# A change to a kernel

A Trainium2 kernel in raw Bass. Each change is traced through the code before it is run; then its result is given, and at the end why.

## The inputs

From the reference program:

~~~python
D_MODEL = 1024
BATCH = 1
SEQ = 256
DEPTH = 2
CHUNK = 64
D_MIX = D_MODEL
HEAD_DIM = 64
LRU_WIDTH = D_MIX // 4
LRU_BLOCKS = 4
LRU_BLOCK_W = LRU_WIDTH // LRU_BLOCKS
LRU_CONV = 4
LRU_C = 8.0
SWA_HEADS = (D_MIX // 4) // HEAD_DIM
SWA_KV_HEADS = 2
SWA_GROUP = SWA_HEADS // SWA_KV_HEADS
SWA_WINDOW = 128
SWA_WIN_CHUNKS = SWA_WINDOW // CHUNK
DIFF_HEADS = (D_MIX // 2) // (2 * HEAD_DIM)
DIFF_VDIM = 2 * HEAD_DIM
Q_BLOCK = 128
REL_BUCKETS = 32
REL_MAX_DIST = 128
N_BIAS_HEADS = SWA_HEADS + DIFF_HEADS
D_FF = 2816
EPS = 1e-6
NEG_INF = -1e30
IN_SPLITS = (
    LRU_WIDTH,
    LRU_WIDTH,
    SWA_HEADS * HEAD_DIM,
    SWA_KV_HEADS * HEAD_DIM,
    SWA_KV_HEADS * HEAD_DIM,
    DIFF_HEADS * 2 * HEAD_DIM,
    DIFF_HEADS * 2 * HEAD_DIM,
    DIFF_HEADS * DIFF_VDIM,
)
D_IN = sum(IN_SPLITS)
IN_OFFSETS = tuple(int(v) for v in np.cumsum(IN_SPLITS)[:-1])
kernel_name = 'hybrid_parallel_heads_streaming_encoder'
~~~

The reference program's inputs, by name, type and shape:

~~~text
x: float32 [1, 256, 1024]
rel_bias: float32 [32, 8]
ffn1_norm_pre: float32 [2, 1024]
ffn1_norm_post: float32 [2, 1024]
ffn1_w_gate: float32 [2, 1024, 2816]
ffn1_w_up: float32 [2, 1024, 2816]
ffn1_w_down: float32 [2, 2816, 1024]
mix_norm_pre: float32 [2, 1024]
mix_norm_post: float32 [2, 1024]
w_in: float32 [2, 1024, 2560]
w_out: float32 [2, 1024, 1024]
lru_conv_w: float32 [2, 4, 256]
lru_conv_b: float32 [2, 256]
lru_w_a: float32 [2, 4, 64, 64]
lru_b_a: float32 [2, 256]
lru_w_x: float32 [2, 4, 64, 64]
lru_b_x: float32 [2, 256]
lru_lambda: float32 [2, 256]
swa_sinks: float32 [2, 4]
diff_lambda_q1: float32 [2, 64]
diff_lambda_k1: float32 [2, 64]
diff_lambda_q2: float32 [2, 64]
diff_lambda_k2: float32 [2, 64]
diff_head_gain: float32 [2, 4, 128]
ffn2_norm_pre: float32 [2, 1024]
ffn2_norm_post: float32 [2, 1024]
ffn2_w_gate: float32 [2, 1024, 2816]
ffn2_w_up: float32 [2, 1024, 2816]
ffn2_w_down: float32 [2, 2816, 1024]
~~~

## The kernel

This version passes the check below. Parts that the changes do not touch are left out, as marked.

~~~python
import math
from contextlib import ExitStack
import numpy as np
import concourse.bass as bass
from concourse import mybir
F32 = mybir.dt.float32
F32R = mybir.dt.float32r
I32 = mybir.dt.int32
ALU = mybir.AluOpType
ACT = mybir.ActivationFunctionType
AX = mybir.AxisListType.X
P = 128
L, S, D, FF = 2, 256, 1024, 2816
NT = S // P
KT = D // P
PAIRS = FF // (2 * P)
UC = 2 * P
HD = 64
HALF = D // 2
EPS = 1e-6
SCALE = HD ** -0.5
NEG = -1e30
RING = 5
LAG = 2
FFN_ORDER = []
# ... lines 26 to 29 left out
TAIL = tuple(range(PAIRS - 1 - LAG, PAIRS))
FFN_ORDER += [("down", pair_) for pair_ in TAIL]
FFN_UNITS = len(FFN_ORDER)
assert FFN_UNITS == 3 * PAIRS
LRU_X, LRU_G, SWQ, SWKV, DQ, DK, DV = "lru_x", "lru_g", "swq", "swkv", "dq", "dk", "dv"
COLUMN = {LRU_X: 0, LRU_G: 256, SWQ: 512, SWKV: 768, DQ: 1024, DK: 1536, DV: 2048}
IN_ORDER = ((DV, 0), (DV, 1), (DQ, 0), (DK, 0), (DQ, 1), (DK, 1), (LRU_X, 0), (SWQ, 0), (SWKV, 0), (LRU_G, 0))
IN_UNITS = len(IN_ORDER)
U_DQ0, U_DK0, U_DQ1, U_DK1, U_LRU_X, U_SWQ, U_SWKV, U_LRU_G = range(2, 10)
OUT_KT = (4, 6, 0, 2)
OUT_A, OUT_B, OUT_LRU, OUT_SWA = range(4)
OUT_UNITS = len(OUT_KT)
MIX_UNITS = IN_UNITS + OUT_UNITS
LAYER_UNITS = 2 * FFN_UNITS + MIX_UNITS
ALL_UNITS = L * LAYER_UNITS
STAGES = 3 * L
JOBS = 3
JOB_A, JOB_B, JOB_SWA = 0, 1, 2
JOB_KT = (4, 6, 2)
SHIFTS = 384
PC_CONV = 0
PC_CB, PC_BA, PC_BX, PC_LAM = 8, 10, 12, 14
PC_N = 16
N_PARAMS = 4 + 2 + 4 + 4 + 3
POOL_LINKS = 8
GELU_C = math.sqrt(2.0 / math.pi)
POST, PRE = 0, 1
def stage_unit(s, n):
    l, part = divmod(s, 3)
    return l * LAYER_UNITS + (0, FFN_UNITS, FFN_UNITS + MIX_UNITS)[part] + n
def ffn_unit(s, kind, pair):
    return stage_unit(s, FFN_ORDER.index((kind, pair)))
def last_unit(s):
    return stage_unit(s, (MIX_UNITS if s % 3 == 1 else FFN_UNITS) - 1)
def ffn_number(s):
    return 2 * (s // 3) + (1 if s % 3 == 2 else 0)
def pair_number(s, i):
    return ffn_number(s) * (PAIRS - 1) + i - 1
def hid_number(s, i):
    return ffn_number(s) * PAIRS + i
def apart_number(l, u, t):
    within = 2 * (u - U_DQ0) + t if u <= U_SWKV else 2 * (U_SWKV - U_DQ0) + 1 + t
    return l * (2 * (IN_UNITS - 2) - 1) + within
def quarter(s, t, h):
    return 4 * s + 2 * t + h
def root_number(s, t, kind):
    if s == 0:
        return t
    return 4 * s - 2 + (t if s == STAGES else 2 * t + kind)
class Chain:
    def __init__(self, eng, sem):
        self.eng, self.sem, self.n = eng, sem, 0
    def link(self, ins):
        self.n += 1
        ins.then_inc(self.sem, 1)
        self.eng.wait_ge(self.sem, self.n)
def program(nc, a, consts, out):
    ctx = ExitStack()
    with ctx:
        def sb(name, shape, dt=F32):
            return ctx.enter_context(nc.sbuf_tensor(name, shape, dt))
        def sem(name):
            return ctx.enter_context(nc.semaphore(name))
        ring_base = (nc.sbuf_base + 31) // 32 * 32
        raw = sb("raw", [P, RING, 2048])
        wlo = nc.alloc_sbuf_tensor_at("wlo", [P, RING, 2048], F32R, offset=ring_base)
        whi = sb("whi", [P, RING, 2048], F32R)
# ... lines 97 to 127 left out
        pool_tmp = sb("pool_tmp", [P, 2, S])
        onehot, vec, table = prob[0:32, 0:SHIFTS], prob[0:8, 512:512 + SHIFTS], prob[0:32, 1000:1008]
        tile_small = up_small
        ss = sb("ss", [P, 2, 2, 2])
# ... lines 132 to 137 left out
        nw = sb("nw", [P, 4, 4])
        sm = sb("sm", [P, 16, 8])
        UP = ctx.enter_context(nc.psum_tensor("UP", [P, 2048], F32))
        Y = ctx.enter_context(nc.psum_tensor("Y", [P, 2048], F32))
        shifts = nc.dram_tensor("shift_rows", [8, SHIFTS], F32, kind="Internal").ap()
        scratch = nc.dram_tensor("shift_scratch", [8, P, SHIFTS], F32, kind="Internal").ap()
        x_loaded = [sem(f"x_loaded{t}") for t in range(NT)]
        consts_loaded, ident_loaded = sem("consts_loaded"), sem("ident_loaded")
        vec_done, vec_copied, vec_stored, vec_spread, shifted_loaded = (
            sem(n) for n in ("vec_done", "vec_copied", "vec_stored", "vec_spread", "shifted_loaded"))
        bias_ready = sem("bias_ready")
        raw_loaded = [sem(f"raw_loaded{i}") for i in range(RING)]
        hi_ready, lo_ready, unit_used = sem("hi_ready"), sem("lo_ready"), sem("unit_used")
        pre_loaded, post_loaded, params_loaded = sem("pre_loaded"), sem("post_loaded"), sem("params_loaded")
        y_banks, y_squared, y_weighed = sem("y_banks"), sem("y_squared"), sem("y_weighed")
        x_half, x_squared = sem("x_half"), sem("x_squared")
        root_base, root_ready = sem("root_base"), sem("root_ready")
        xs_ready, xs_turned, xT_hi, xT_lo = sem("xs_ready"), sem("xs_turned"), sem("xT_hi"), sem("xT_lo")
        tok_first, tok_tanh, tok_hid, tok_turned = (sem(n) for n in ("tok_first", "tok_tanh", "tok_hid", "tok_turned"))
        gate_low, up_low = sem("gate_low"), sem("up_low")
        gate_sum, up_sum = sem("gate_sum"), sem("up_sum")
        gate_tanh, swished = sem("gate_tanh"), sem("swished")
        hid_ready, hid_hi, hid_lo = sem("hid_ready"), sem("hid_hi"), sem("hid_lo")
        first_tile, tile_low, tile_sum, tile_copied = (sem(n) for n in ("first_tile", "tile_low", "tile_sum", "tile_copied"))
        scores_done, logits_ready = sem("scores_done"), sem("logits_ready")
# ... lines 163 to 167 left out
        conv_ready, gates_done, gates_tanh = sem("conv_ready"), sem("gates_done"), sem("gates_tanh")
        decay_tanh, decay_sqrt = sem("decay_tanh"), sem("decay_sqrt")
        g_squared, g_cubed, g_tanh, lru_ready = sem("g_squared"), sem("g_cubed"), sem("g_tanh"), sem("lru_ready")
        dve_order, pool_order, out_done = sem("dve_order"), sem("pool_order"), sem("out_done")
        pad_zero, eps_set = sem("pad_zero"), sem("eps_set")
        block = ctx.enter_context(nc.Block())
        def cols(k, w):
            return w[:, k % RING, :].rearrange("p (k n) -> p k n", k=KT)
        def rows(k, w):
            return w[:, k % RING, :].rearrange("p (k n) -> p k n", k=2)
        def bank(ps, b, lo=0, hi=512):
            return ps[:, 512 * b + lo:512 * b + hi]
        def feature_half(h):
            return slice(HALF * h, HALF * h + HALF)
        def hidden(i):
            r = i % 4
            return yT[:, 2 * r:2 * r + 2, :, :]
        def wait_y_bank(eng, s, b):
            if b < 2 * NT - 1:
                eng.wait_ge(y_banks, s * (2 * NT - 1) + b + 1)
            else:
                eng.wait_ge(unit_used, last_unit(s) + 1)
        def wait_tile_read(eng, l, u, t):
            eng.wait_ge(tile_sum, apart_number(l, u, t) + 1)
        def wait_values_copied(eng, l, n):
            eng.wait_ge(tile_copied, 5 * l + n)
# ... lines 194 to 197 left out
        def maps_hi(t):
            return t[:, 0:1024].rearrange("p (m s) -> p m s", m=4)
        def maps_lo(t):
            return t[:, 1024:1536].rearrange("p (m s) -> p m s", m=4)
        SCORE_BANKS = (bank(Y, 0), bank(Y, 1), bank(Y, 2), bank(Y, 3))
        TURN_HI = (bank(UP, 2), bank(UP, 2), UP[:, 0:1024])
        TURN_LO = (bank(UP, 3), bank(UP, 3), bank(UP, 2))
        VALUES = (bank(UP, 2), bank(UP, 2), bank(UP, 0))
        OUT_TURNED = (bank(UP, 3), bank(UP, 1), bank(UP, 3))
        GATES = (bank(UP, 3), bank(UP, 0))
        @block.sync
        def _(sp):
            def row(t, l):
                return t[l:l + 1, :].rearrange("a n -> (a n)").partition_broadcast(P)
            def load(k, dst, src):
                if k >= RING:
                    sp.wait_ge(unit_used, k - RING + 1)
                sp.dma_start(dst, src).then_inc(raw_loaded[k % RING], 16)
            def load_cols(k, w, l, col):
                load(k, cols(k, raw), w[l].rearrange("(k p) n -> p k n", p=P)[:, :, col:col + UC])
            def load_rows(k, w, l, kt):
                load(k, rows(k, raw), w[l, kt * P:(kt + 2) * P, :].rearrange("(k p) n -> p k n", p=P))
            def load_pre(s):
                if s:
                    sp.wait_ge(xs_ready, quarter(s - 1, 1, 1) + 1)
                l, part = divmod(s, 3)
                sp.dma_start(gains[:, 0, :], row(a[("ffn1_norm_pre", "mix_norm_pre", "ffn2_norm_pre")[part]], l)).then_inc(pre_loaded, 16)
            def load_post(s):
                if s:
                    sp.wait_ge(y_weighed, 4 * s)
                l, part = divmod(s, 3)
                sp.dma_start(gains[:, 1, :], row(a[("ffn1_norm_post", "mix_norm_post", "ffn2_norm_post")[part]], l)).then_inc(post_loaded, 16)
            def ffn(s, first=0):
                l, part = divmod(s, 3)
                wg, wu, wd = (a[("ffn1_w_" if part == 0 else "ffn2_w_") + n] for n in ("gate", "up", "down"))
                for n, (kind, i) in enumerate(FFN_ORDER):
                    k = stage_unit(s, n)
                    if n >= first:
                        if kind == "down":
                            load_rows(k, wd, l, 2 * i)
                        else:
                            load_cols(k, wg if kind == "gate" else wu, l, i * UC)
                    if n == 9:
                        load_post(s)
                    if n == 12 and s + 1 < STAGES:
                        load_pre(s + 1)
            def mixer(s):
                l = s // 3
                for u, (kind, part) in enumerate(IN_ORDER):
                    load_cols(stage_unit(s, u), a["w_in"], l, COLUMN[kind] + UC * part)
                    if u == 7:
                        load_post(s)
                    if u == 8:
                        load_pre(s + 1)
                for n, kt in enumerate(OUT_KT):
                    load_rows(stage_unit(s, IN_UNITS + n), a["w_out"], l, kt)
            sp.dma_start(x[:, 0, :], a["x"][0, 0:P, :]).then_inc(x_loaded[0], 16)
            sp.dma_start(ident[:, :], consts["ident"][:, :]).then_inc(ident_loaded, 16)
            load_pre(0)
            load_cols(0, a["ffn1_w_gate"], 0, 0)
            sp.dma_start(x[:, 1, :], a["x"][0, P:2 * P, :]).then_inc(x_loaded[1], 16)
            for s in range(STAGES):
                if s % 3 == 1:
                    mixer(s)
                else:
                    ffn(s, 1 if s == 0 else 0)
            for t in range(NT):
                for h in range(2):
                    sp.wait_ge(x_half, quarter(STAGES - 1, t, h) + 1)
                    sp.dma_start(out[0, t * P:(t + 1) * P, feature_half(h)], x[:, t, feature_half(h)]).then_inc(out_done, 16)
            sp.wait_ge(out_done, 16 * 2 * NT)
        @block.gpsimd
        def _(pool):
            G = nc.gpsimd
            def row(t, l):
                return t[l:l + 1, :].rearrange("a n -> (a n)").partition_broadcast(P)
            def small_parameters(l):
                if l:
                    pool.wait_ge(x_half, quarter(3 * l - 2, 1, 1) + 1)
                pool.wait_ge(pad_zero, 1)
                for i, name in enumerate(("lru_conv_b", "lru_b_a", "lru_b_x", "lru_lambda")):
                    pool.dma_start(par[:, PC_CB + 2 * i:PC_CB + 2 * i + 2].unsqueeze(2),
                                   a[name].rearrange("l (t p) -> l p t", p=P)[l:l + 1].rearrange("a p t -> p t a"),
                                   allow_slow_non_contiguous=True).then_inc(params_loaded, 16)
                for t in range(2):
                    pool.dma_start(par[:, PC_CONV + 4 * t:PC_CONV + 4 * t + 4].unsqueeze(2),
                                   a["lru_conv_w"][l:l + 1, :, t * P:(t + 1) * P].rearrange("a j p -> p j a"),
                                   allow_slow_non_contiguous=True).then_inc(params_loaded, 16)
                for i, name in enumerate(("lru_w_a", "lru_w_x")):
                    for h in range(2):
# ... lines 288 to 293 left out
                pool.dma_start(laminit[:, :], row(consts["laminit"], l)).then_inc(params_loaded, 16)
            pool.dma_start(onehot[:, :], consts["onehot"][:, :]).then_inc(consts_loaded, 16)
            pool.dma_start(table[:, :], a["rel_bias"][:, :]).then_inc(consts_loaded, 16)
            pool.wait_ge(vec_copied, 1)
            pool.dma_start(shifts[:, :], vec[:, :]).then_inc(vec_stored, 16)
            pool.wait_ge(hi_ready, 8)
            small_parameters(0)
            pool.wait_ge(hi_ready, 12)
            pool.wait_ge(vec_stored, 16)
            pool.dma_start(scratch[:, :, :], shifts[:, :].unsqueeze(1).to_broadcast([8, P, SHIFTS])).then_inc(vec_spread, 16)
            pool.wait_ge(vec_spread, 16)
            pool.dma_start(bias[:, :, :], bass.AP(scratch.tensor, P - 1, [[SHIFTS - 1, P], [P * SHIFTS, 8], [1, S]]))\
# ... lines 306 to 317 left out
                def per_tile(c, step=1):
                    return par[:, c:c + step + 1:step].unsqueeze(2).to_broadcast([P, 2, S])
# ... lines 320 to 328 left out
        def _(pe):
            def unit_ready(k):
                pe.wait_ge(hi_ready, k + 1)
                pe.wait_ge(lo_ready, k + 1)
            def keep_clock(n):
                for _ in range(n):
                    nc.tensor.matmul(bank(UP, 3, 0, P), ident[:, :], ident[:, :], start=True, stop=True)
            def feature_tile(dst, k, c):
                h, o = cols(k, whi), cols(k, wlo)
                for kt in range(KT):
                    nc.tensor.matmul(dst[:, 0:2 * S], h[:, kt, c:c + P], xT[:, kt, :, :].rearrange("p h s -> p (h s)"),
                                     start=kt == 0, stop=False, skip_group_check=True)
                    mm = nc.tensor.matmul(dst[:, S:2 * S], o[:, kt, c:c + P], xT[:, kt, 0, :],
                                          start=False, stop=kt == KT - 1, skip_group_check=True)
                return mm
            def token_rows(k, parts, t, b, first, last):
                h, o = rows(k, whi), rows(k, wlo)
                for n, (act_hi, act_lo) in enumerate(parts):
                    for stat, mov, start, stop in ((act_hi, h, first and n == 0, False), (act_hi, o, False, False),
                                                   (act_lo, h, False, last and n == len(parts) - 1)):
                        mm = nc.tensor.matmul(bank(Y, 2 * t + b), stat[:, t * P:(t + 1) * P],
                                              mov[:, n, 512 * b:512 * b + 512], start=start, stop=stop)
                return mm
            def both_banks(k, parts, t, first=False):
                h, o = rows(k, whi), rows(k, wlo)
                for n, (act_hi, act_lo) in enumerate(parts):
                    for stat, mov, start in ((act_hi, h, first and n == 0), (act_hi, o, False), (act_lo, h, False)):
                        for b in range(2):
                            mm = nc.tensor.matmul(bank(Y, 2 * t + b), stat[:, t * P:(t + 1) * P],
                                                  mov[:, n, 512 * b:512 * b + 512], start=start, stop=False)
                return mm
            def turn(s, t, h):
                pe.wait_ge(xs_ready, quarter(s, t, h) + 1)
                for kt in range(4 * h, 4 * h + 4):
                    tr = nc.tensor.transpose(UP[:, 1024 * t + P * kt:1024 * t + P * kt + P],
                                             xs[:, t, kt * P:(kt + 1) * P], ident[:, :])
                tr.then_inc(xs_turned, 1)
            def token_units(s, t, first_signal):
                units = stage_unit(s, 0), stage_unit(s, 1)
                tok = slice(t * P, t * P + P)
                for n, k in enumerate(units):
                    unit_ready(k)
                    for kt in range(KT):
                        if n == 0 and kt % 4 == 0:
                            pe.wait_ge(xT_hi, quarter(s, t, kt // 4) + 1)
                        dst = bank(Y, 2 * t + n, 0, UC)
                        nc.tensor.matmul(dst, xT[:, kt, 0, tok], cols(k, whi)[:, kt, :], start=kt == 0, stop=False)
                        nc.tensor.matmul(dst, xT[:, kt, 0, tok], cols(k, wlo)[:, kt, :], start=False, stop=False)
                for n, k in enumerate(units):
                    for kt in range(KT):
                        if n == 0 and kt % 4 == 0:
                            pe.wait_ge(xT_lo, quarter(s, t, kt // 4) + 1)
                        mm = nc.tensor.matmul(bank(Y, 2 * t + n, 0, UC), xT[:, kt, 1, tok], cols(k, whi)[:, kt, :],
                                              start=False, stop=kt == KT - 1)
                    mm.then_inc(unit_used if t else first_signal, 1)
            def enter(s, first_signal, turned_parts):
                for h in range(turned_parts, 2):
                    turn(s, 0, h)
                token_units(s, 0, first_signal)
                if s:
                    pe.wait_ge(x_half, quarter(s - 1, 1, 0) + 1)
                    keep_clock(3)
                    pe.wait_ge(x_squared, quarter(s, 1, 1) + 1)
                    keep_clock(3)
                for h in range(2):
                    turn(s, 1, h)
                token_units(s, 1, first_signal)
            def ffn(s):
                f = ffn_number(s)
                def hidden_parts(i):
                    return [(hidden(i)[:, n, 0, :], hidden(i)[:, n, 1, :]) for n in range(2)]
                def hidden_ready(i):
                    pe.wait_ge(hid_lo, hid_number(s, i) + 1)
                def gate_unit(i):
                    k = ffn_unit(s, "gate", i)
                    if i > 1:
                        pe.wait_ge(gate_sum, pair_number(s, i - 1) + 1)
                    unit_ready(k)
                    feature_tile(bank(UP, 0), k, 0)
                    feature_tile(bank(UP, 1), k, P).then_inc(unit_used, 1)
                def up_unit(i):
                    k = ffn_unit(s, "up", i)
                    if i > 1:
                        pe.wait_ge(up_sum, pair_number(s, i - 1) + 1)
                    unit_ready(k)
                    feature_tile(bank(UP, 2), k, 0)
                    feature_tile(bank(UP, 3), k, P).then_inc(unit_used, 1)
                def turn_first_pair():
                    for t in range(NT):
                        pe.wait_ge(tok_hid, 2 * f + t + 1)
                        for c in range(2):
                            tr = nc.tensor.transpose(bank(Y, 0, S * c + P * t, S * c + P * t + P),
                                                     hid[:, t, c * P:(c + 1) * P], ident[:, :])
                    tr.then_inc(tok_turned, 1)
                pe.wait_ge(xT_lo, quarter(s, 1, 1) + 1)
                gate_unit(1)
                turn_first_pair()
                up_unit(1)
                for i in range(2, PAIRS):
                    gate_unit(i)
                    up_unit(i)
                    if i < PAIRS - 1:
                        k = ffn_unit(s, "down", i - LAG)
                        unit_ready(k)
                        hidden_ready(i - LAG)
                        both_banks(k, hidden_parts(i - LAG), 0, i == LAG)
                        both_banks(k, hidden_parts(i - LAG), 1, i == LAG).then_inc(unit_used, 1)
                for i in TAIL:
                    k = ffn_unit(s, "down", i)
                    unit_ready(k)
                    hidden_ready(i)
                    if i < TAIL[-1]:
                        both_banks(k, hidden_parts(i), 0)
                    else:
                        for b in range(2):
                            token_rows(k, hidden_parts(i), 0, b, False, True).then_inc(y_banks, 1)
                for i in TAIL:
                    k = ffn_unit(s, "down", i)
                    if i < TAIL[-1]:
                        both_banks(k, hidden_parts(i), 1).then_inc(unit_used, 1)
                    else:
                        token_rows(k, hidden_parts(i), 1, 0, False, True).then_inc(y_banks, 1)
                        if s + 1 < STAGES:
                            turn(s + 1, 0, 0)
                        token_rows(k, hidden_parts(i), 1, 1, False, True).then_inc(unit_used, 1)
            def scores(l, j):
                u = {JOB_A: U_DK0, JOB_B: U_DK1, JOB_SWA: U_SWKV}[j]
# ... lines 456 to 472 left out
            def turned_weights(j):
                return logit if j == JOB_SWA else prob
# ... lines 475 to 504 left out
            def turn_output(l, j):
                pe.wait_ge(att_ready, l * JOBS + j + 1)
                for t in range(NT):
                    for f in range(2):
                        tr = nc.tensor.transpose(OUT_TURNED[j][:, (2 * f + t) * P:(2 * f + t) * P + P], att[:, 2 * t + f, :],
                                                 ident[:, :])
                tr.then_inc(attT_done, 1)
# ... lines 512 to 520 left out
            def mixer(s):
# ... lines 522 to 542 left out
                def out_unit(n):
                    return stage_unit(s, IN_UNITS + n)
                def mixed(n):
                    kt = OUT_KT[n]
                    return [(yT[:, kt + i, 0, :], yT[:, kt + i, 1, :]) for i in range(2)]
                def out_ready(n, order):
                    unit_ready(out_unit(n))
                    pe.wait_ge(mix_lo, l * OUT_UNITS + order)
# ... lines 551 to 579 left out
                out_ready(OUT_A, 1)
                both_banks(out_unit(OUT_A), mixed(OUT_A), 0, True)
                wait_tile_read(pe, l, U_LRU_G, 1)
                turn_output(l, JOB_B)
                both_banks(out_unit(OUT_A), mixed(OUT_A), 1, True).then_inc(unit_used, 1)
                out_ready(OUT_B, 2)
                pe.wait_ge(gates_tanh, 2 * l + 2)
# ... lines 587 to 589 left out
                both_banks(out_unit(OUT_B), mixed(OUT_B), 1).then_inc(unit_used, 1)
                turn_output(l, JOB_SWA)
                out_ready(OUT_LRU, 3)
                both_banks(out_unit(OUT_LRU), mixed(OUT_LRU), 0)
                out_ready(OUT_SWA, 4)
                for b in range(2):
                    token_rows(out_unit(OUT_SWA), mixed(OUT_SWA), 0, b, False, True).then_inc(y_banks, 1)
                both_banks(out_unit(OUT_LRU), mixed(OUT_LRU), 1).then_inc(unit_used, 1)
                token_rows(out_unit(OUT_SWA), mixed(OUT_SWA), 1, 0, False, True).then_inc(y_banks, 1)
                token_rows(out_unit(OUT_SWA), mixed(OUT_SWA), 1, 1, False, True).then_inc(unit_used, 1)
                turn(s + 1, 0, 0)
            pe.wait_ge(ident_loaded, 16)
            keep_clock(6)
            pe.wait_ge(consts_loaded, 32)
            nc.tensor.matmul(UP[0:8, 0:SHIFTS], table[:, :], onehot[:, :], start=True, stop=True).then_inc(vec_done, 1)
            pe.wait_ge(vec_copied, 1)
            for s in range(STAGES):
                enter(s, first_tile if s % 3 == 1 else tok_first, 1 if s else 0)
                if s % 3 == 1:
                    mixer(s)
                else:
                    ffn(s)
        @block.scalar
        def _(act):
            A = nc.scalar
            def split(k):
                if k >= ALL_UNITS:
                    return
                act.wait_ge(raw_loaded[k % RING], (k // RING + 1) * 16)
                if k >= RING:
                    act.wait_ge(unit_used, k - RING + 1)
                A.activation(whi[:, k % RING, :], raw[:, k % RING, :], ACT.Copy).then_inc(hi_ready, 1)
            def square_y(s, t, b):
                wait_y_bank(act, s - 1, 2 * t + b)
                A.activation(junk[:, feature_half(b)], bank(Y, 2 * t + b), ACT.Square,
                             accum_out=ss[:, t, POST, b:b + 1]).then_inc(y_squared, 1)
            def square_x(s, t, h):
                if s:
                    act.wait_ge(x_half, quarter(s - 1, t, h) + 1)
                else:
                    act.wait_ge(x_loaded[t], 16)
                A.activation(junk[:, feature_half(h)], x[:, t, feature_half(h)], ACT.Square,
                             accum_out=ss[:, t, PRE, h:h + 1]).then_inc(x_squared, 1)
            def norm_root(s, t, kind):
                factor = 1.0 if kind == PRE or (s - 1) % 3 == 1 else 0.5
                if kind == POST:
                    act.wait_ge(y_squared, quarter(s - 1, t, 1) + 1)
                else:
                    act.wait_ge(x_squared, quarter(s, t, 1) + 1)
                act.wait_ge(root_base, root_number(s, t, kind) + 1)
                A.activation(root[:, t, kind:kind + 1], ss[:, t, kind, 1:2], ACT.Sqrt, scale=1.0 / (D * factor * factor),
                             bias=base_sum[:, t, kind:kind + 1]).then_inc(root_ready, 1)
            def turned_hi(s, t, h):
                act.wait_ge(xs_turned, quarter(s, t, h) + 1)
                A.activation(xT[:, 4 * h:4 * h + 4, 0, t * P:t * P + P],
                             bank(UP, 2 * t + h).rearrange("p (k s) -> p k s", k=4), ACT.Copy).then_inc(xT_hi, 1)
            def load_root_table():
                act.wait_ge(eps_set, 1)
                A.activation(nw[:, 3, 3:4], epsb[:, :], ACT.Sqrt)
            def enter(s, splits):
                for t in range(NT):
                    if s:
                        square_y(s, t, 0)
                        if t:
                            turned_hi(s, 0, 1)
                        square_y(s, t, 1)
                        norm_root(s, t, POST)
                        if t == 0:
                            for k in splits:
                                split(k)
                    for h in range(2):
                        square_x(s, t, h)
                    norm_root(s, t, PRE)
                    if s == 0 and t == 1:
                        split(1)
                    for h in range(2):
                        if not (s and t == 0 and h == 1):
                            turned_hi(s, t, h)
                    if s == 0 and t == 0:
                        split(0)
            def ffn(s):
                f = ffn_number(s)
                def hidden_hi(i):
                    act.wait_ge(hid_ready, pair_number(s, i) + 1)
                    if i >= 4:
                        act.wait_ge(unit_used, ffn_unit(s, "down", i - 4) + 1)
                    A.activation(hidden(i)[:, :, 0, :], hid[:, :, :], ACT.Copy).then_inc(hid_hi, 1)
                def token_tanh(t):
                    if t == 0:
                        act.wait_ge(tok_first, 2 * f + 1)
                    else:
                        act.wait_ge(unit_used, ffn_unit(s, "gate", 0) + 1)
                    A.activation(tanh[:, t, :], bank(Y, 2 * t, 0, UC), ACT.Tanh, scale=0.5).then_inc(tok_tanh, 1)
                def first_hidden_hi():
                    act.wait_ge(tok_turned, f + 1)
                    A.activation(hidden(0)[:, :, 0, :], bank(Y, 0).rearrange("p (c s) -> p c s", c=2), ACT.Copy).then_inc(hid_hi, 1)
                def gate_parts(i, lead):
                    act.wait_ge(unit_used, ffn_unit(s, "gate", i) + 1)
                    A.activation(gate_small[:, :, :], UP[:, 0:1024].rearrange("p (f c) -> p f c", f=2)[:, :, S:2 * S],
                                 ACT.Copy).then_inc(gate_low, 1)
                    lead()
                    act.wait_ge(gate_sum, pair_number(s, i) + 1)
                    if i == 1:
                        act.wait_ge(tok_hid, 2 * f + 2)
                    A.activation(tanh[:, :, :], gate[:, :, :], ACT.Tanh, scale=0.5).then_inc(gate_tanh, 1)
                def up_parts(i):
                    act.wait_ge(unit_used, ffn_unit(s, "up", i) + 1)
                    A.activation(up_small[:, :, :], UP[:, 1024:2048].rearrange("p (f c) -> p f c", f=2)[:, :, S:2 * S],
                                 ACT.Copy).then_inc(up_low, 1)
                split(stage_unit(s, 2))
                token_tanh(0)
                split(stage_unit(s, 3))
                token_tanh(1)
                split(stage_unit(s, 4))
                split(stage_unit(s, 5))
                for i in range(1, PAIRS):
                    ahead = 4 if i < PAIRS - 1 else 3
                    gate_parts(i, lambda: split(ffn_unit(s, "gate", i) + 4))
                    if i == 1:
                        first_hidden_hi()
                    up_parts(i)
                    split(ffn_unit(s, "up", i) + 4)
                    hidden_hi(i)
                    if LAG <= i < PAIRS - 1:
                        split(ffn_unit(s, "down", i - LAG) + 4)
                    if s % 3 == 0 and i == 3:
                        small_parameters(s // 3)
                load_root_table()
            def mixer(s):
                l = s // 3
                def values_copy(u, t):
                    if t == 0:
                        act.wait_ge(first_tile, l * IN_UNITS + u + 1)
                    else:
                        act.wait_ge(unit_used, stage_unit(s, u) + 1)
                    A.activation(dv[:, t, S * u:S * u + S], bank(Y, 2 * t + u, 0, UC), ACT.Copy).then_inc(tile_copied, 1)
                def tile(u, t):
                    if t:
                        act.wait_ge(unit_used, stage_unit(s, u) + 1)
                    else:
                        act.wait_ge(first_tile, l * IN_UNITS + u + 1)
                    if u == U_SWKV and t == 1:
                        A.activation(swv[:, :, :].rearrange("p t n -> p (t n)"), bank(UP, 1, 0, S), ACT.Copy).then_inc(tile_copied, 1)
                        return
                    n = apart_number(l, u, t)
                    if n > 1:
                        act.wait_ge(tile_sum, n - 1)
                    A.activation(tile_small[:, n % 2, :], bank(UP, t, S, 2 * S), ACT.Copy).then_inc(tile_low, 1)
                def exps(j, between):
                    act.wait_ge(logits_ready, l * JOBS + j + 1)
# ... lines 740 to 749 left out
                def copy_turned(j):
                    act.wait_ge(turned, l * JOBS + j + 1)
                    n, probT = (4, logit) if j == JOB_SWA else (2, prob)
                    A.activation(probT[:, 0:2 * n * P], TURN_HI[j][:, 0:2 * n * P], ACT.Copy)
                    A.activation(probT[:, 1024:1024 + n * P], TURN_LO[j][:, 0:n * P], ACT.Copy).then_inc(turned_copied, 1)
                def square_output(j):
                    act.wait_ge(att_done, l * JOBS + j + 1)
                    A.activation(junk[:, 0:512], VALUES[j], ACT.Square).then_inc(att_squared, 1)
                def output_hi(j):
                    act.wait_ge(attT_done, l * JOBS + j + 1)
                    kt = JOB_KT[j]
                    A.activation(yT[:, kt:kt + 2, 0, :], OUT_TURNED[j].rearrange("p (f s) -> p f s", f=2), ACT.Copy).then_inc(mix_hi, 1)
                def gate_tanhs(g):
                    act.wait_ge(gates_done, 2 * l + g + 1)
                    act.wait_ge(sp_ready, l + 1)
                    for t in range(2):
                        th = A.activation(lru_tanh[:, g, t, :], GATES[g][:, S * t:S * t + S], ACT.Tanh,
                                          scale=0.5, bias=sm[:, 14, 2 * g + t:2 * g + t + 1])
                    th.then_inc(gates_tanh, 1)
# ... lines 769 to 776 left out
                def sp(n):
                    split(stage_unit(s, n))
# ... lines 779 to 827 left out
                act.wait_ge(lru_ready, l + 1)
                A.activation(yT[:, 0:2, 0, :], lru_out[:, :, :], ACT.Copy).then_inc(mix_hi, 1)
                output_hi(JOB_SWA)
                sp(15)
            def small_parameters(l):
                act.wait_ge(sp_abs, l + 1)
                A.activation(sm[:, 8, 0:2], sm[:, 7, 0:2], ACT.Exp, scale=-1.0)
                A.activation(sm[:, 0, 4:6], sm[:, 0, 0:2], ACT.Exp).then_inc(sp_exp, 1)
            load_root_table()
            for s in range(STAGES):
                enter(s, [stage_unit(s, 1)] if s and s % 3 != 2 else [])
                if s % 3 == 1:
                    mixer(s)
                else:
                    ffn(s)
            for t in range(NT):
                for b in range(2):
                    square_y(STAGES, t, b)
                norm_root(STAGES, t, POST)
        @block.vector
        def _(dve):
            chain = Chain(dve, dve_order)
            link = chain.link
            V = nc.vector
            def split(k):
                if k >= ALL_UNITS:
                    return
                dve.wait_ge(hi_ready, k + 1)
                V.tensor_tensor(wlo[:, k % RING, :], raw[:, k % RING, :], whi[:, k % RING, :].bitcast(F32),
                                ALU.subtract).then_inc(lo_ready, 1)
            def rsqrt4(y, sums, scale, eps):
                v, half, w, t = (nw[:, i, 0:4] for i in range(4))
                def times_squared(factor):
                    link(V.tensor_tensor(w, y, y, ALU.mult))
                    link(V.tensor_tensor(w, w, factor, ALU.mult))
                link(V.tensor_scalar(v, sums, scale, eps, ALU.mult, ALU.add))
                V.tensor_scalar(half, v, -0.5, None, ALU.mult)
                link(V.tensor_scalar(y.bitcast(I32), v.bitcast(I32), -0.5, 1597463007.0, ALU.mult, ALU.add))
                times_squared(v)
                link(V.tensor_scalar(t, w, 0.375, -1.25, ALU.mult, ALU.add))
                link(V.tensor_tensor(t, t, w, ALU.mult))
                link(V.scalar_tensor_tensor(y, t, 1.875, y, ALU.add, ALU.mult))
                times_squared(half)
                link(V.scalar_tensor_tensor(y, w, 1.5, y, ALU.add, ALU.mult))
            def norm_base(s, t, kind):
                factor = 1.0 if kind == PRE or (s - 1) % 3 == 1 else 0.5
                scale, eps = 1.0 / (D * factor * factor), EPS / (factor * factor)
                if kind == POST:
# ... lines 876 to 880 left out
            def norm_scale(s, t, kind):
                factor = 1.0 if kind == PRE or (s - 1) % 3 == 1 else 0.5
                y, w, half = rs[:, t, kind:kind + 1], rw[:, t, kind:kind + 1], half_sum[:, t, kind, 1:2]
                if kind == POST:
# ... lines 885 to 892 left out
            def weigh_y(s, t, b):
                dve.wait_ge(post_loaded, 16 * s)
                dve.wait_ge(y_squared, quarter(s - 1, t, b) + 1)
                V.tensor_tensor(xs[:, t, feature_half(b)], bank(Y, 2 * t + b), gains[:, 1, feature_half(b)], ALU.mult).then_inc(y_weighed, 1)
            def add_y(s, t, h):
                dve.wait_ge(y_weighed, quarter(s - 1, t, h) + 1)
                part = x[:, t, feature_half(h)]
                V.scalar_tensor_tensor(part, xs[:, t, feature_half(h)], rs[:, t, POST:POST + 1], part, ALU.mult, ALU.add).then_inc(x_half, 1)
            def weigh_x(s, t, h):
                dve.wait_ge(pre_loaded, 16 * (s + 1))
                if s:
                    dve.wait_ge(x_half, quarter(s - 1, t, h) + 1)
                V.scalar_tensor_tensor(xs[:, t, feature_half(h)], x[:, t, feature_half(h)], rs[:, t, PRE:PRE + 1],
                                       gains[:, 0, feature_half(h)], ALU.mult, ALU.mult).then_inc(xs_ready, 1)
            def turned_lo(s, t, h):
                dve.wait_ge(xT_hi, quarter(s, t, h) + 1)
                tok = slice(t * P, t * P + P)
                V.tensor_tensor(xT[:, 4 * h:4 * h + 4, 1, tok], bank(UP, 2 * t + h).rearrange("p (k s) -> p k s", k=4),
                                xT[:, 4 * h:4 * h + 4, 0, tok].bitcast(F32), ALU.subtract).then_inc(xT_lo, 1)
            def post(s, t, between=lambda: None):
                weigh_y(s, t, 0)
                norm_base(s, t, POST)
                between()
                weigh_y(s, t, 1)
                norm_scale(s, t, POST)
                for h in range(2):
                    add_y(s, t, h)
            def pre(s, t):
                norm_base(s, t, PRE)
                norm_scale(s, t, PRE)
                for h in range(2):
                    weigh_x(s, t, h)
            def enter(s, splits):
                if s:
                    post(s, 0)
                    for k in splits:
                        split(k)
                    pre(s, 0)
                    post(s, 1, lambda: turned_lo(s, 0, 0))
                    turned_lo(s, 0, 1)
                    pre(s, 1)
                else:
                    pre(0, 0)
                    turned_lo(0, 0, 0)
                    turned_lo(0, 0, 1)
                    split(0)
                    pre(0, 1)
                    split(1)
                turned_lo(s, 1, 0)
                turned_lo(s, 1, 1)
            def ffn(s):
                f = ffn_number(s)
                def token_hidden(t):
                    dve.wait_ge(tok_tanh, 2 * f + t + 1)
                    link(V.scalar_tensor_tensor(gate[:, t, :], tanh[:, t, :], 1.0, bank(Y, 2 * t, 0, UC), ALU.add, ALU.mult))
                    if t == 0:
                        dve.wait_ge(tok_first, 2 * f + 2)
                    else:
                        dve.wait_ge(unit_used, ffn_unit(s, "up", 0) + 1)
                    V.scalar_tensor_tensor(hid[:, t, :], gate[:, t, :], 0.5, bank(Y, 2 * t + 1, 0, UC), ALU.mult, ALU.mult).then_inc(tok_hid, 1)
                def first_hidden_lo():
                    dve.wait_ge(hid_hi, hid_number(s, 0) + 1)
                    V.tensor_tensor(hidden(0)[:, :, 1, :], bank(Y, 0).rearrange("p (c s) -> p c s", c=2),
                                    hidden(0)[:, :, 0, :].bitcast(F32), ALU.subtract).then_inc(hid_lo, 1)
                def hidden_lo(i):
                    dve.wait_ge(hid_hi, hid_number(s, i) + 1)
                    V.tensor_tensor(hidden(i)[:, :, 1, :], hid[:, :, :], hidden(i)[:, :, 0, :].bitcast(F32), ALU.subtract).then_inc(hid_lo, 1)
                def gate_parts(i, lead):
                    dve.wait_ge(gate_low, pair_number(s, i) + 1)
                    if i > 1:
                        dve.wait_ge(hid_ready, pair_number(s, i - 1) + 1)
                    else:
                        dve.wait_ge(tok_hid, 2 * f + 2)
                    V.tensor_tensor(gate[:, :, :], UP[:, 0:1024].rearrange("p (f c) -> p f c", f=2)[:, :, 0:S],
                                    gate_small[:, :, :], ALU.add).then_inc(gate_sum, 1)
                    lead()
                    dve.wait_ge(gate_tanh, pair_number(s, i) + 1)
                    V.scalar_tensor_tensor(gate[:, :, :], tanh[:, :, :], 1.0, gate[:, :, :], ALU.add, ALU.mult).then_inc(swished, 1)
                def up_parts(i):
                    dve.wait_ge(up_low, pair_number(s, i) + 1)
                    V.tensor_tensor(up[:, :, :], UP[:, 1024:2048].rearrange("p (f c) -> p f c", f=2)[:, :, 0:S],
                                    up_small[:, :, :], ALU.add).then_inc(up_sum, 1)
                    dve.wait_ge(swished, pair_number(s, i) + 1)
                    dve.wait_ge(up_sum, pair_number(s, i) + 1)
                    if i == 1:
                        dve.wait_ge(tok_turned, f + 1)
                    V.scalar_tensor_tensor(hid[:, :, :], gate[:, :, :], 0.5, up[:, :, :], ALU.mult, ALU.mult).then_inc(hid_ready, 1)
                split(stage_unit(s, 2))
                token_hidden(0)
                split(stage_unit(s, 3))
                token_hidden(1)
                split(stage_unit(s, 4))
                split(stage_unit(s, 5))
                for i in range(1, PAIRS):
                    gate_parts(i, lambda: split(ffn_unit(s, "gate", i) + 4))
                    if i == 1:
                        first_hidden_lo()
                    up_parts(i)
                    split(ffn_unit(s, "up", i) + 4)
                    hidden_lo(i)
                    if LAG <= i < PAIRS - 1:
                        split(ffn_unit(s, "down", i - LAG) + 4)
                    if s % 3 == 0 and i == 3:
                        small_parameters(s // 3)
# ... lines 997 to 1019 left out
            def mixer(s):
                l = s // 3
                def sp(n):
                    split(stage_unit(s, n))
# ... lines 1024 to 1106 left out
                def output_lo(n, kt, src):
                    dve.wait_ge(mix_hi, l * OUT_UNITS + n)
                    V.tensor_tensor(yT[:, kt:kt + 2, 1, :], src, yT[:, kt:kt + 2, 0, :].bitcast(F32), ALU.subtract).then_inc(mix_lo, 1)
                def job_lo(j, n):
                    output_lo(n, JOB_KT[j], OUT_TURNED[j].rearrange("p (f s) -> p f s", f=2))
                def recurrence_inputs():
                    dve.wait_ge(decay_tanh, l + 1)
                    dve.wait_ge(gates_tanh, 2 * l + 2)
                    dve.wait_ge(gates_done, 2 * l + 2)
                    link(V.scalar_tensor_tensor(lru_conv[:, :, :], lru_tanh[:, 1, :, :], 1.0, lru_conv[:, :, :], ALU.add, ALU.mult))
                    link(V.scalar_tensor_tensor(lru_conv[:, :, :], lru_a[:, :, :], 1.0, lru_conv[:, :, :], ALU.add, ALU.mult))
                def recurrence():
                    dve.wait_ge(decay_sqrt, l + 1)
                    link(V.tensor_tensor(lru_conv[:, :, :], lru_conv[:, :, :], lru_sqrt[:, :, :], ALU.mult))
                    for t in range(2):
                        ins = V.tensor_tensor_scan(lru_out[:, t, :], lru_a[:, t, :], lru_conv[:, t, :], 0.0, ALU.mult, ALU.add)
                    link(ins)
                    V.scalar_tensor_tensor(lru_out[:, :, :], lru_out[:, :, :], 0.25, lru_gtanh[:, :, :], ALU.mult, ALU.mult).then_inc(lru_ready, 1)
                def gelu_gate():
                    dve.wait_ge(g_tanh, l + 1)
                    link(V.scalar_tensor_tensor(lru_gtanh[:, :, :], lru_gtanh[:, :, :], 1.0, lg[:, :, :], ALU.add, ALU.mult))
# ... lines 1128 to 1161 left out
                job_lo(JOB_B, 2)
                sp(13)
                gelu_gate()
                recurrence()
                job_output(JOB_SWA)
                output_lo(3, 0, lru_out[:, :, :])
                sp(14)
                job_lo(JOB_SWA, 4)
                sp(15)
            V.memset(epsb[:, :], EPS).then_inc(eps_set, 1)
            V.memset(lx[:, :, 0:3], 0.0)
            V.memset(lruw[:, :, :, :], 0.0).then_inc(pad_zero, 1)
            dve.wait_ge(vec_done, 1)
            V.tensor_copy(vec[:, :], UP[0:8, 0:SHIFTS]).then_inc(vec_copied, 1)
            for s in range(STAGES):
                enter(s, [stage_unit(s, 1)] if s and s % 3 != 2 else [])
                if s % 3 == 1:
                    mixer(s)
                else:
                    ffn(s)
            for t in range(NT):
                post(STAGES, t)
def shape_constants():
    rel = np.arange(SHIFTS) - (S - 1)
    side, exact = 16, 8
    n = np.abs(rel)
# ... lines 1188 to 1191 left out
    return {
        "onehot": (np.arange(32)[:, None] == bucket[None, :]).astype(np.float32),
        "ident": np.eye(P, dtype=np.float32),
        "laminit": np.array([[v, 1.0 - v] for v in init], np.float32),
    }
NAMES = ["x", "rel_bias", "ffn1_norm_pre", "ffn1_norm_post", "ffn1_w_gate", "ffn1_w_up", "ffn1_w_down",
# ... lines 1198 to 1201 left out
def kernel(**inputs):
# ... lines 1203 to 1206 left out
    for name in NAMES:
        arr = np.ascontiguousarray(inputs[name])
        arrays[f"in_{name}"] = arr
        a[name] = nc.dram_tensor(f"in_{name}", arr.shape, mybir.dt.from_np(arr.dtype), kind="ExternalInput").ap()
    for name, arr in shape_constants().items():
        arrays[f"const_{name}"] = arr
        consts[name] = nc.dram_tensor(f"const_{name}", arr.shape, F32, kind="ExternalInput").ap()
    out = nc.dram_tensor("out_dram", (1, S, D), F32, kind="ExternalOutput").ap()
# ... lines 1215 to 1218 left out
~~~

## The check

Each version is built for the chip and then run in the instruction-level simulator with its race detector on. The run must end, and the outputs must be finite and agree with the reference within bounds. A version can fail by a data race, a semaphore race, a deadlock, NaN or inf, wrong values, a read of memory that it has not written, or a refusal by the build. The simulator fills memory that was never written with NaN and refuses most reads of bytes that still belong to an earlier tile. The race detector takes semaphore waits and drains, with what follows from them, as order. Queue order serves between TensorE's matmuls and transposes, except in the row-tile case below; on another engine it does not order a compute instruction's write after an earlier compute instruction's read, whatever the distance. It also counts as data races, when nothing orders them, two engines on one PSUM bank and 32-partition quadrant, reads included; two matmuls from different row tiles of one tiling mode into one bank and quadrant; and two Pool instructions in which different Q7 cores both read or both write the same 16 partitions, the cores being counted from each operand's start partition. A wait on an engine's compute instruction covers its earlier compute instructions. Most reads of SBUF or PSUM bytes last written under another tensor's name are refused, padding included.

## Change 1, to the kernel above

~~~diff
--- before.py
+++ after.py
@@ -147,6 +147,7 @@
             sem(n) for n in ("vec_done", "vec_copied", "vec_stored", "vec_spread", "shifted_loaded"))
         bias_ready = sem("bias_ready")
         raw_loaded = [sem(f"raw_loaded{i}") for i in range(RING)]
+        first_loaded, first_hi, first_lo = sem("first_loaded"), sem("first_hi"), sem("first_lo")
         hi_ready, lo_ready, unit_used = sem("hi_ready"), sem("lo_ready"), sem("unit_used")
         pre_loaded, post_loaded, params_loaded = sem("pre_loaded"), sem("post_loaded"), sem("params_loaded")
         y_banks, y_squared, y_weighed = sem("y_banks"), sem("y_squared"), sem("y_weighed")
@@ -254,13 +255,16 @@
             sp.dma_start(x[:, 0, :], a["x"][0, 0:P, :]).then_inc(x_loaded[0], 16)
             sp.dma_start(ident[:, :], consts["ident"][:, :]).then_inc(ident_loaded, 16)
             load_pre(0)
-            load_cols(0, a["ffn1_w_gate"], 0, 0)
+            for h in range(2):
+                sp.dma_start(cols(0, raw)[:, 4 * h:4 * h + 4, :],
+                             a["ffn1_w_gate"][0, HALF * h:HALF * h + HALF, 0:UC].rearrange("(k p) n -> p k n", p=P)).then_inc(raw_loaded[0] if h else first_loaded, 16)
+            load_cols(1, a["ffn1_w_up"], 0, 0)
             sp.dma_start(x[:, 1, :], a["x"][0, P:2 * P, :]).then_inc(x_loaded[1], 16)
             for s in range(STAGES):
                 if s % 3 == 1:
                     mixer(s)
                 else:
-                    ffn(s, 1 if s == 0 else 0)
+                    ffn(s, 2 if s == 0 else 0)
             for t in range(NT):
                 for h in range(2):
                     sp.wait_ge(x_half, quarter(STAGES - 1, t, h) + 1)
@@ -367,8 +371,14 @@
                 units = stage_unit(s, 0), stage_unit(s, 1)
                 tok = slice(t * P, t * P + P)
                 for n, k in enumerate(units):
-                    unit_ready(k)
+                    if k or t:
+                        unit_ready(k)
                     for kt in range(KT):
+                        if k == t == kt == 0:
+                            pe.wait_ge(first_hi, 1)
+                            pe.wait_ge(first_lo, 1)
+                        elif k == t == 0 and kt == 4:
+                            unit_ready(k)
                         if n == 0 and kt % 4 == 0:
                             pe.wait_ge(xT_hi, quarter(s, t, kt // 4) + 1)
                         dst = bank(Y, 2 * t + n, 0, UC)
@@ -385,7 +395,10 @@
                 for h in range(turned_parts, 2):
                     turn(s, 0, h)
                 token_units(s, 0, first_signal)
-                if s:
+                if s == 0:
+                    pe.wait_ge(consts_loaded, 32)
+                    nc.tensor.matmul(UP[0:8, 0:SHIFTS], table[:, :], onehot[:, :], start=True, stop=True).then_inc(vec_done, 1)
+                else:
                     pe.wait_ge(x_half, quarter(s - 1, 1, 0) + 1)
                     keep_clock(3)
                     pe.wait_ge(x_squared, quarter(s, 1, 1) + 1)
@@ -421,6 +434,8 @@
                                                      hid[:, t, c * P:(c + 1) * P], ident[:, :])
                     tr.then_inc(tok_turned, 1)
                 pe.wait_ge(xT_lo, quarter(s, 1, 1) + 1)
+                if s == 0:
+                    pe.wait_ge(vec_copied, 1)
                 gate_unit(1)
                 turn_first_pair()
                 up_unit(1)
@@ -599,10 +614,7 @@
                 token_rows(out_unit(OUT_SWA), mixed(OUT_SWA), 1, 1, False, True).then_inc(unit_used, 1)
                 turn(s + 1, 0, 0)
             pe.wait_ge(ident_loaded, 16)
-            keep_clock(6)
-            pe.wait_ge(consts_loaded, 32)
-            nc.tensor.matmul(UP[0:8, 0:SHIFTS], table[:, :], onehot[:, :], start=True, stop=True).then_inc(vec_done, 1)
-            pe.wait_ge(vec_copied, 1)
+            keep_clock(12)
             for s in range(STAGES):
                 enter(s, first_tile if s % 3 == 1 else tok_first, 1 if s else 0)
                 if s % 3 == 1:
@@ -619,6 +631,10 @@
                 if k >= RING:
                     act.wait_ge(unit_used, k - RING + 1)
                 A.activation(whi[:, k % RING, :], raw[:, k % RING, :], ACT.Copy).then_inc(hi_ready, 1)
+            def split_first(h):
+                act.wait_ge(raw_loaded[0] if h else first_loaded, 16)
+                part = slice(1024 * h, 1024 * h + 1024)
+                A.activation(whi[:, 0, part], raw[:, 0, part], ACT.Copy).then_inc(hi_ready if h else first_hi, 1)
             def square_y(s, t, b):
                 wait_y_bank(act, s - 1, 2 * t + b)
                 A.activation(junk[:, feature_half(b)], bank(Y, 2 * t + b), ACT.Square,
@@ -660,13 +676,14 @@
                     for h in range(2):
                         square_x(s, t, h)
                     norm_root(s, t, PRE)
-                    if s == 0 and t == 1:
-                        split(1)
+                    if s == t == 0:
+                        split_first(0)
                     for h in range(2):
                         if not (s and t == 0 and h == 1):
                             turned_hi(s, t, h)
-                    if s == 0 and t == 0:
-                        split(0)
+                    if s == t == 0:
+                        split_first(1)
+                        split(1)
             def ffn(s):
                 f = ffn_number(s)
                 def hidden_hi(i):
@@ -855,6 +872,10 @@
                 dve.wait_ge(hi_ready, k + 1)
                 V.tensor_tensor(wlo[:, k % RING, :], raw[:, k % RING, :], whi[:, k % RING, :].bitcast(F32),
                                 ALU.subtract).then_inc(lo_ready, 1)
+            def split_first(h):
+                dve.wait_ge(hi_ready if h else first_hi, 1)
+                part = slice(1024 * h, 1024 * h + 1024)
+                V.tensor_tensor(wlo[:, 0, part], raw[:, 0, part], whi[:, 0, part].bitcast(F32), ALU.subtract).then_inc(lo_ready if h else first_lo, 1)
             def rsqrt4(y, sums, scale, eps):
                 v, half, w, t = (nw[:, i, 0:4] for i in range(4))
                 def times_squared(factor):
@@ -933,13 +954,17 @@
                     pre(s, 1)
                 else:
                     pre(0, 0)
+                    split_first(0)
                     turned_lo(0, 0, 0)
                     turned_lo(0, 0, 1)
-                    split(0)
+                    split_first(1)
+                    split(1)
                     pre(0, 1)
-                    split(1)
                 turned_lo(s, 1, 0)
                 turned_lo(s, 1, 1)
+                if s == 0:
+                    dve.wait_ge(vec_done, 1)
+                    V.tensor_copy(vec[:, :], UP[0:8, 0:SHIFTS]).then_inc(vec_copied, 1)
             def ffn(s):
                 f = ffn_number(s)
                 def token_hidden(t):
@@ -1171,8 +1196,6 @@
             V.memset(epsb[:, :], EPS).then_inc(eps_set, 1)
             V.memset(lx[:, :, 0:3], 0.0)
             V.memset(lruw[:, :, :, :], 0.0).then_inc(pad_zero, 1)
-            dve.wait_ge(vec_done, 1)
-            V.tensor_copy(vec[:, :], UP[0:8, 0:SHIFTS]).then_inc(vec_copied, 1)
             for s in range(STAGES):
                 enter(s, [stage_unit(s, 1)] if s and s % 3 != 2 else [])
                 if s % 3 == 1:
~~~

### Trace

1. The hunks, in order.
- New semaphores `first_loaded`, `first_hi`, `first_lo`.
- SP: unit 0 is loaded by two DMAs into halves of `raw` slot 0, on `first_loaded` and `raw_loaded[0]`. Unit 1 is loaded explicitly, and `ffn(s, 2 ...)` starts at n = 2.
- PE `token_units`: unit 0 at t = 0 waits per half.
- PE `enter`: at s = 0 the `vec` matmul into UP bank 0 now sits between the two token tiles.
- PE `ffn`: `vec_copied` is waited on before `gate_unit(1)`.
- PE start: the matmul and its waits go; `keep_clock(12)` in UP bank 3.
- ACT: `split_first`, and new places for units 0 and 1 in `enter`.
- DVE: `split_first`, reordered splits, and the `vec` copy moved to the end of `enter(0)`.

2. Load shapes. `a["ffn1_w_gate"][0, HALF * h:HALF * h + HALF, 0:UC]` is [512, 256], rearranged to [128, 4, 256]. The destination `cols(0, raw)[:, 4h:4h+4, :]` is [128, 4, 256], which is elements 0–1023 or 1024–2047 of slot 0. Row 512h + 128k + p lands at k-tile 4h + k, as the whole load placed it. The slice `1024 * h` in both `split_first` bodies names the same half.

3. Is unit 1 the up weight? FFN_ORDER's first lines are left out. `token_hidden(1)` waits on `ffn_unit(s, "up", 0)` before it reads bank `2 * t + 1`, which `token_units` fills from unit 1. `load_cols(1, a["ffn1_w_up"], 0, 0)` therefore matches. Starting at n = 2 neither repeats nor skips a unit.

4. Semaphore totals. `raw_loaded[0]` gets 16 from the second half only, so unit 5's wait for 32 still holds. `hi_ready` and `lo_ready` get one from `split_first(1)` and one from `split(1)`, so they stand at 2 after unit 1, as `unit_ready(1)` needs. The two in-flight DMAs of unit 0 have separate semaphores, so the shared-count hazard that the Trainium skill's DMA page describes does not arise.

5. Aliasing. `ring_base` is taken just before `raw` is made, and `wlo` is placed at that offset, so `wlo` overlays `raw`. Does ACT ever read `raw` bytes already renamed? DVE `split_first(0)` writes `wlo` elements 0–1023 after `first_hi`, so ACT has read those bytes. ACT `split_first(1)` reads 1024–2047, still last written by the second DMA. DVE `split_first(1)` follows `hi_ready` 1. Each half changes name only after its last `raw` reader other than the in-place subtract itself.

6. PE reads of unit 0. At k = t = kt = 0 it waits `first_hi` and `first_lo`; kt 0–3 read columns 0–1023 of `whi` and `wlo`. At kt = 4 `unit_ready(0)` waits for `hi_ready` and `lo_ready` of 1, covering 1024–2047. For k = 1, and for any unit at t = 1, `if k or t` keeps the full wait. In later stages k is nonzero, so the old path applies.

7. Reuse of slot 0 by unit 5. SP waits `unit_used` 1, set by PE at t = 1 after `unit_ready(0)`. That `lo_ready` wait covers DVE's earlier `split_first(0)`, and the `hi_ready` wait covers both ACT halves. ACT's split of unit 5 waits on `unit_used` too, and DVE's waits on `hi_ready` 6. No reader of the old halves is left unordered.

8. UP bank 0, the riskiest move. `turn(0, 0, 0)` fills UP columns 0–511, read by ACT `turned_hi(0,0,0)` and DVE `turned_lo(0,0,0)`. Can the `vec` matmul overwrite or collide with these reads? The second loop of `token_units(0, 0)` waits `xT_lo` 1 at kt 0 and 2 at kt 4; each follows the matching `xT_hi`. Both readers are thus finished before the matmul. This also orders it after the transposes, so its 32-row contraction needs no queue order across row tiles.

9. After that matmul, PE writes UP banks 2 and 3 in `turn(0, 1, h)`, then Y banks 2 and 3. ACT and DVE read UP 2 and 3. DVE reads UP bank 0 after `vec_done`. The next PE write to bank 0 is `gate_unit(1)`, behind `pe.wait_ge(vec_copied, 1)`. The copy has the bank alone, which satisfies the bank × quadrant rule on the Trainium skill's PSUM page. `feature_tile` opens with `start=True` over all 512 columns, so bits left by the `vec` matmul do no harm.

10. Operands of `vec`. `table` and `onehot` are covered by `consts_loaded` 32. The copy writes `prob[0:8, 512:896]`, apart from columns 0–383 and 1000–1007. Pool still waits `vec_copied` before storing `vec`. The declaration of `prob` is left out; the printed lines of `enter` name no other write to it.

11. Could the new order deadlock? DVE `pre(0,0)` needs ACT's root, issued before any split on ACT. Then `first_hi` follows the first DMA alone. PE turns tile 0 from `xs_ready`, which DVE has given; ACT makes `xT_hi` 1 and 2, then units 0's second half and 1. DVE makes `xT_lo` 1 and 2, then `lo_ready` 1 and 2, then `pre(0,1)`. PE's token tile 0 needs these, `pre(0,1)` apart, and `first_lo`, which DVE gives before `xT_lo` 1.

12. Second tile. ACT's `square_x(0,1,h)` needs `x_loaded[1]`; its root needs DVE `pre(0,1)`, which stands behind nothing that waits on tile 1 (`norm_base` is partly left out). PE issues the `vec` matmul, then turns on `xs_ready` 3 and 4. ACT and DVE turn tile 1, DVE passes `vec_done`, and PE passes `xT_lo` 4 and `vec_copied` 1. Pool's wait blocks only parameters needed later. The chain runs to its end.

13. Removed waits. PE's early `vec_copied` guarded bank 0 against `turn(0,0,0)`; that transpose now precedes the matmul, so the guard moves to `gate_unit(1)`. `keep_clock(12)` reads `ident` after `ident_loaded` and writes UP bank 3, rewritten by PE in `turn(0,1,1)` with the same 128-row tile, where queue order serves.

14. Forecast: no fault was found. The riskiest new access is the `vec` matmul into UP bank 0, closed before by the `xT_lo` waits in `token_units` and after by `vec_copied`. The half-slot overlay of `raw` and `wlo` is closed by `first_hi` and `hi_ready` 1. The version should pass; what remains is the left-out lines.

Verdict before the run: it passes the check (chance of passing: 92 in 100).

### Result

The version passed the check. It also gave the right result on a Trainium2 chip.

## Why change 1 passed

A near version failed with a semaphore race:

~~~text
SemaphoreRace: Activation (I-6444) waits for semaphore $110 raw_loaded0 >= 16, which can be met by SP (I-56) (incremented it to 16) and also by SP (I-57) (incremented it to 32): on hardware the wait may pass after either.
~~~

From that version to this one:

~~~diff
--- before.py
+++ after.py
@@ -148,5 +148,5 @@
         bias_ready = sem("bias_ready")
         raw_loaded = [sem(f"raw_loaded{i}") for i in range(RING)]
-        first_hi, first_lo = sem("first_hi"), sem("first_lo")
+        first_loaded, first_hi, first_lo = sem("first_loaded"), sem("first_hi"), sem("first_lo")
         hi_ready, lo_ready, unit_used = sem("hi_ready"), sem("lo_ready"), sem("unit_used")
         pre_loaded, post_loaded, params_loaded = sem("pre_loaded"), sem("post_loaded"), sem("params_loaded")
@@ -179,6 +179,4 @@
         def bank(ps, b, lo=0, hi=512):
             return ps[:, 512 * b + lo:512 * b + hi]
-        def loaded_count(k):
-            return 16 * (k // RING + 1) + (16 if k % RING == 0 else 0)
         def feature_half(h):
             return slice(HALF * h, HALF * h + HALF)
@@ -260,5 +258,5 @@
             for h in range(2):
                 sp.dma_start(cols(0, raw)[:, 4 * h:4 * h + 4, :],
-                             a["ffn1_w_gate"][0, HALF * h:HALF * h + HALF, 0:UC].rearrange("(k p) n -> p k n", p=P)).then_inc(raw_loaded[0], 16)
+                             a["ffn1_w_gate"][0, HALF * h:HALF * h + HALF, 0:UC].rearrange("(k p) n -> p k n", p=P)).then_inc(raw_loaded[0] if h else first_loaded, 16)
             load_cols(1, a["ffn1_w_up"], 0, 0)
             sp.dma_start(x[:, 1, :], a["x"][0, P:2 * P, :]).then_inc(x_loaded[1], 16)
@@ -630,10 +628,10 @@
                 if k >= ALL_UNITS:
                     return
-                act.wait_ge(raw_loaded[k % RING], loaded_count(k))
+                act.wait_ge(raw_loaded[k % RING], (k // RING + 1) * 16)
                 if k >= RING:
                     act.wait_ge(unit_used, k - RING + 1)
                 A.activation(whi[:, k % RING, :], raw[:, k % RING, :], ACT.Copy).then_inc(hi_ready, 1)
             def split_first(h):
-                act.wait_ge(raw_loaded[0], 16 * h + 16)
+                act.wait_ge(raw_loaded[0] if h else first_loaded, 16)
                 part = slice(1024 * h, 1024 * h + 1024)
                 A.activation(whi[:, 0, part], raw[:, 0, part], ACT.Copy).then_inc(hi_ready if h else first_hi, 1)
~~~

The easiest place to break is the split load of unit 0. Two SP DMAs into the halves of `raw` slot 0 are in flight together, and ACT must know which one has landed. Here `.then_inc(raw_loaded[0] if h else first_loaded, 16)` gives each its own semaphore, and `act.wait_ge(raw_loaded[0] if h else first_loaded, 16)` has one possible source.

In the near version both DMAs incremented `raw_loaded[0]`, and the wait was `16 * h + 16`. The message says that wait for 16 can be met by I-56 or by I-57. ACT could then have copied a half that had not landed. The Trainium skill's DMA page states the same rule: each engine posts its own +1, so two DMAs in flight on one semaphore can fill each other's count. Message and page agree.

The other exposed place is UP bank 0, now written by the `vec` matmul after `turn(0, 0, 0)`. The `xT_lo` waits in `token_units` finish the ACT and DVE reads first, and `pe.wait_ge(vec_copied, 1)` holds back `gate_unit(1)`. The result also includes a run with the right values on a chip. A chip run of the near version: not run.

The trace in hindsight. The forecast was right. Step 4 decided it: the two loads have separate semaphores, and unit 5's count of 32 still holds. Step 8 closed UP bank 0.

Step 12 is false in "Pool's wait blocks only parameters needed later": in Pool's program `pool.wait_ge(vec_copied, 1)` also stands before the `shifts` store, the `scratch` spread and the `bias` load. No cycle follows: DVE's `vec` copy waits on `vec_done`, and the matmul that gives it needs from Pool only `consts_loaded`, whose two DMAs Pool issues before that wait.

Step 3 inferred unit 1's kind because the first FFN_ORDER lines are left out, and steps 10 and 12 leaned on a declaration and `norm_base` lines not printed. The result bears out all three.

To carry over. When one load is split into two DMAs that are in flight together and a consumer waits for the first alone, check that each DMA increments a semaphore of its own, and that later counts on the old semaphore still add up.
